# A change to a kernel

A Trainium2 kernel in raw Bass. Each change is traced through the code before it is run; then its result is given, and at the end why.

## The inputs

From the reference program:

~~~python
D_MODEL = 1024
BATCH = 1
SEQ = 1024
DEPTH = 1
DEC_BATCH = 8
DEC_SEQ = 4
PAST_LEN = 8192
PAGE_SIZE = 128
D_MIX = D_MODEL
D_POOL = D_MIX // 4
POOL_WINDOWS = (2, 4, 8, 16)
N_POOL_GROUPS = len(POOL_WINDOWS)
POOL_GW = D_POOL // N_POOL_GROUPS
POOL_BUF = max(POOL_WINDOWS) - 1
D_SSM = D_MIX - D_POOL
SSM_HEADDIM = 64
SSM_HEADS = D_SSM // SSM_HEADDIM
SSM_GROUPS = 2
SSM_HPG = SSM_HEADS // SSM_GROUPS
SSM_STATE = 128
CONV_W = 4
CONV_DIM = D_SSM + 2 * SSM_GROUPS * SSM_STATE
CHUNK = 128
D_IN = D_POOL + D_SSM + CONV_DIM + SSM_HEADS
N_MEM = 256
MEM_HEADS = 4
MEM_HD = D_MODEL // MEM_HEADS
D_FF = 2816
EPS = 1e-6
kernel_name = 'hybrid_pool_ssd_macaron_decode_step'
~~~

The reference program's inputs, by name, type and shape:

~~~text
x_prompt: float32 [1, 1024, 1024]
x_sample: float32 [8, 4, 1024]
mem_prompt: float32 [1, 256, 1024]
cache_mem_k: float32 [1, 8, 256, 4, 256]
cache_mem_v: float32 [1, 8, 256, 4, 256]
state_pool: float32 [1, 8, 15, 256]
state_conv: float32 [1, 8, 3, 1280]
state_ssm: float32 [1, 8, 12, 64, 128]
g_ffn1: float32 [1, 1024]
w1_gate: float32 [1, 1024, 2816]
w1_up: float32 [1, 1024, 2816]
w1_down: float32 [1, 2816, 1024]
g_mix: float32 [1, 1024]
w_in: float32 [1, 1024, 2316]
conv_w: float32 [1, 4, 1280]
conv_b: float32 [1, 1280]
dt_bias: float32 [1, 12]
a_log: float32 [1, 12]
d_skip: float32 [1, 12]
ssm_norm: float32 [1, 768]
w_pool: float32 [1, 4, 64, 64]
pool_scale: float32 [1, 256]
w_out: float32 [1, 1024, 1024]
g_mem: float32 [1, 1024]
w_mem_k: float32 [1, 1024, 1024]
w_mem_v: float32 [1, 1024, 1024]
g_xq: float32 [1, 1024]
w_xq: float32 [1, 1024, 1024]
w_xo: float32 [1, 1024, 1024]
g_ffn2: float32 [1, 1024]
w2_gate: float32 [1, 1024, 2816]
w2_up: float32 [1, 1024, 2816]
w2_down: float32 [1, 2816, 1024]
g_final: float32 [1024]
~~~

## The kernel

This version passes the check below. Parts that the changes do not touch are left out, as marked.

~~~python
from contextlib import ExitStack
import concourse.bass as bass
from concourse import mybir
F32 = mybir.dt.float32
F32R = mybir.dt.float32r
I32 = mybir.dt.int32
ALU = mybir.AluOpType
ACT = mybir.ActivationFunctionType
AX = mybir.AxisListType
P = 128
D = 1024
KT = D // P
SEQ = 1024
# ... lines 14 to 16 left out
T = SEQ + NS
# ... lines 18 to 24 left out
D_POOL, D_SSM, CONV_DIM, HEADS, HD, ST = 256, 768, 1280, 12, 64, 128
HG = HEADS // 2
CH = SEQ // P
Y_MID = (1, 3, 5)
YT = D_SSM // P
# ... lines 30 to 38 left out
U_F1, U_IN, U_MEM, U_KV, U_OUT, U_XQ, U_XO, U_F2 = 0, 66, 84, 86, 102, 110, 118, 126
# ... lines 40 to 44 left out
def wait(eng, sem, value):
    if not (isinstance(value, int) and value <= 0):
        eng.wait_ge(sem, value)
def cols(n):
    return slice(n * TN, (n + 1) * TN)
def bc(ap, shape):
    return ap.to_broadcast(shape)
def build(nc, A, O):
    ctx = ExitStack()
    with ctx:
# ... lines 55 to 130 left out
        xs = sb("xs", "MID", 4 * T * 4, [P, YT, T])
# ... lines 132 to 152 left out
        dsk = sb("dsk", "HH", 0, [P, YT, HD])
        xdt = [sb("xdt0", "HH", 7168, [P, HEADS, HD]), sb("xdt1", "HH", 4096, [P, HEADS, HD])]
        btok = [sb("btok0", "HH", 22528, [P, 2, P]), sb("btok1", "HH", 2048, [P, 2, P])]
        sm = [sb("sm0", "HH", 23552, [P, 2, P]), sb("sm1", "HH", 3072, [P, 2, P])]
        xde = [sb("xde0", "HL", 20736, [P, HEADS, HD]), sb("xde1", "RB", 0, [P, HEADS, HD])]
        dec = [sb("dec0", "HH", 24576, [P, HEADS, P]), sb("dec1", "HH", 10240, [P, HEADS, P]),
               sb("dec2", "HL", 8448, [P, HEADS, P])]
        eacsT = sb("eacsT", "HH", 28672, [CH * HEADS, P])
        cea = [sb("cea0", "HL", 14592, [P, HEADS, P]), sb("cea1", "HH", 16384, [P, HEADS, P])]
        hT = sb("hT", "HH", 30720, [P, HEADS * HD])
# ... lines 163 to 208 left out
        bank = [ctx.enter_context(nc.psum_tensor(f"bank{i}", [P, 512], F32)) for i in range(8)]
# ... lines 210 to 229 left out
        dve_c = sem("dve_c")
# ... lines 231 to 246 left out
        t1, t1_ev, ud_ready, seg_ready, e_done, sc_ready, sm_done = (
            sem("t1"), sem("t1_ev"), sem("ud_ready"), sem("seg_ready"), sem("e_done"), sem("sc_ready"),
            sem("sm_done"))
        wg_ready, xd_ready, yd_ready, yo_ready, st_ready, yc_done, hc_ready, h_upd, yt_ready, y_ev, g_done = (
            sem("wg_ready"), sem("xd_ready"), sem("yd_ready"), sem("yo_ready"), sem("st_ready"), sem("yc_done"),
            sem("hc_ready"), sem("h_upd"), sem("yt_ready"), sem("y_ev"), sem("g_done"))
        s_hout = sem("s_hout")
        acs_c, c_ready, xe_ready, h0_sc, c_sum = (sem("acs_c"), sem("c_ready"), sem("xe_ready"),
# ... lines 255 to 275 left out
        wv = {n: kview(n) for n in ("w1_gate", "w1_up", "w1_down", "w2_gate", "w2_up", "w2_down", "w_in", "w_out",
# ... lines 277 to 283 left out
        def chunk(q):
            ch, M = (8, NS) if q == 0 else (q - 1, P)
            return ch, M, slice(ch * P, ch * P + M)
# ... lines 287 to 306 left out
        def slot_of(w):
            return (0, 1, 4, 5)[(w - U_KV) % 4] if U_KV <= w < U_OUT else w % 6
# ... lines 309 to 312 left out
        def x_bank(half):
            return bank[(4, 5, 7)[half % 3]]
        block = ctx.enter_context(nc.Block())
        def wait_slot(eng, w, i):
            if isinstance(i, int):
                w, i = w + 6 * i, 0
                if U_KV <= w < U_OUT:
# ... lines 320 to 325 left out
                if U_OUT <= w < U_OUT + 6:
                    k = w - U_OUT
# ... lines 328 to 335 left out
                if U_OUT <= w < U_F2:
                    group, second = divmod((w - U_OUT) // 2, 2)
# ... lines 338 to 349 left out
        def _(eng):
            def unit(u, src, i=None):
                w = u if i is None else u + 6 * i
                wait(eng, w_ready, w - 1)
                dst = raws[ring(u)][:, :].rearrange("p (a b) -> p a b", a=src.shape[1])
                eng.dma_start(dst, src).then_inc(w_dma[ring(u)], 16)
# ... lines 356 to 364 left out
            def ffn_unit(u0, name, i, j):
                kind = ("gate", "up", "gate", "up", "down", "down")[j]
                view = wv[f"{name}_{kind}"]
# ... lines 368 to 372 left out
                unit(u0 + j, src, i)
# ... lines 374 to 399 left out
            for k in range(4):
                unit(U_IN + k, wv["w_in"][:, :, IN_BLOCKS[k] * P:(IN_BLOCKS[k] + 1) * P])
# ... lines 402 to 404 left out
            eng.dma_start(wdt[:, :, :], wv["w_in"][:, :, 2304:2316]).then_inc(s_wdt, 16)
# ... lines 406 to 413 left out
            for k in range(4, 6):
                unit(U_IN + k, wv["w_in"][:, :, IN_BLOCKS[k] * P:(IN_BLOCKS[k] + 1) * P])
# ... lines 416 to 419 left out
            def tail_out(m):
                eng.wait_ge(tail_c, m + 1)
                s = m % 2
                if m < 10:
                    c = slice(m * P, (m + 1) * P)
# ... lines 425 to 427 left out
                else:
                    c = slice((m - 10) * P, (m - 9) * P)
# ... lines 430 to 433 left out
            unit(U_IN + 6, wv["w_in"][:, :, IN_BLOCKS[6] * P:(IN_BLOCKS[6] + 1) * P])
            for k in range(7, 18):
                unit(U_IN + k, wv["w_in"][:, :, IN_BLOCKS[k] * P:(IN_BLOCKS[k] + 1) * P])
# ... lines 437 to 440 left out
            for t in range(2):
                unit(U_MEM + t, mp[:, t:t + 1, :])
            tail_out(10)
            tail_out(11)
            def kv_unit(j):
                half, k = j // 4 % 2, j % 4 * 2
                unit(U_KV + j, wv[("w_mem_k", "w_mem_v")[j // 8]][:, k:k + 2, 512 * half:512 * half + 512])
# ... lines 448 to 455 left out
            def dec_load(q_):
                eng.dma_start(dec[(q_ - 1) % 3][:, :, :].rearrange("p h l -> p (h l)"),
                              acs_row.rearrange("r l -> (r l)")[HEADS * P * (q_ - 1):HEADS * P * q_].partition_broadcast(P))\
                   .then_inc(s_x[(q_ - 1) % 3], 16)
            def cea_load(q_):
                eng.dma_start(cea[q_ % 2][:, :, :].rearrange("p h l -> p (h l)"),
# ... lines 462 to 490 left out
            for k in range(2):
                unit(U_OUT + k, wv["w_out"][:, :, k * P:(k + 1) * P])
# ... lines 493 to 495 left out
            dec_load(2)
            eng.wait_ge(s_h0[0], 48)
            cea_load(2)
            kv_out(3)
            for j in range(YT):
                eng.wait_ge(s_h0n, YT + j + 1)
                eng.dma_start(h0_out.rearrange("p (b j) n -> p b j n", j=YT)[:, 4:8, j, :], h0[:, 4:8, j, :])\
# ... lines 503 to 522 stand in the diff
            eng.wait_ge(c_sum, CH + 1)
            eng.dma_start(x[:, 0:YT, cols(2)], x_spill[:, 0:YT, cols(2)]).then_inc(s_back[2], 16)
            for k in (6, 7):
                unit(U_OUT + k, wv["w_out"][:, :, k * P:(k + 1) * P])
            eng.wait_ge(po_lo, NT)
            eng.dma_start(x[:, YT:KT, :], x_spill[:, YT:KT, :]).then_inc(s_brow, 16)
            for k in range(4):
                unit(U_XQ + k, wv["w_xq"][:, :, k * P:(k + 1) * P])
# ... lines 531 to 533 left out
            for k in range(4, 8):
                unit(U_XQ + k, wv["w_xq"][:, :, k * P:(k + 1) * P])
# ... lines 536 to 545 left out
            for k in range(4):
                unit(U_XO + k, wv["w_xo"][:, :, k * P:(k + 1) * P])
# ... lines 548 to 559 left out
            for k in range(4, 6):
                unit(U_XO + k, wv["w_xo"][:, :, k * P:(k + 1) * P])
# ... lines 562 to 565 left out
            for k in (6, 7):
                unit(U_XO + k, wv["w_xo"][:, :, k * P:(k + 1) * P])
# ... lines 568 to 586 left out
        def _(eng):
# ... lines 588 to 626 left out
            xh = xb[:, 0:D_SSM].rearrange("p (h d) -> p h d", d=HD)
            eng.wait_ge(t1_ev, 2)
            eng.tensor_tensor(xdt_s[:, :, :], xh, bc(dt_[0:NS, 8, :].unsqueeze(2), [NS, HEADS, HD]), ALU.mult).then_inc(xd_ready, 1)
            eng.tensor_tensor(xde_s[:, :, :], xh, bc(dedt[0:NS, 8, :].unsqueeze(2), [NS, HEADS, HD]), ALU.mult).then_inc(xd_ready, 1)
# ... lines 631 to 633 left out
            for b in range(NB):
                eng.wait_ge(s_h0t, 2 * b + 2)
                eng.tensor_tensor(h0[:, b, :, :], h0[:, b, :, :], bc(ea_s[:, :, NS + b].unsqueeze(2), [P, YT, ST]), ALU.mult)\
                   .then_inc(h0_sc, 1)
            eng.wait_ge(y_ev, 1)
            smp = slice(SEQ, T)
            eng.tensor_tensor(xs[:, :, smp], xs[:, :, smp], z[:, :, smp], ALU.mult).then_inc(g_done, 1)
            def end_weight(q_):
                eng.wait_ge(xd_ready, 2 + q_)
                wait(eng, st_ready, q_ - 2)
                if q_ == 1:
# ... lines 645 to 650 stand in the diff
                a = z[:, :, chunk(q_)[2]]
                eng.wait_ge(r_sq, 11 + q_ + 1)
                link(eng.tensor_tensor(a[:, 0:3, :], a[:, 0:3, :], a[:, 3:6, :], ALU.add))
                link(eng.tensor_tensor(a[:, 0, :], a[:, 0, :], a[:, 1, :], ALU.add))
                eng.tensor_tensor(a[:, 0, :], a[:, 0, :], a[:, 2, :], ALU.add).then_inc(g_done, 1)
            end_weight(1)
            end_weight(2)
            for q_ in range(2, CH + 1):
                eng.wait_ge(h_upd, q_ - 1)
                eng.tensor_tensor(hc[:, :].rearrange("p (h d) -> p h d", d=HD),
                                  hT[:, :].rearrange("p (h d) -> p h d", d=HD),
                                  bc(cd[:, q_ - 1, :].unsqueeze(2), [P, HEADS, HD]), ALU.mult).then_inc(hc_ready, 1)
                if q_ < CH:
                    end_weight(q_ + 1)
            add_squares(CH - 1)
            add_squares(CH)
# ... lines 667 to 689 left out
        def _(eng):
            c = [0]
            def hi_unit(u0, j, i):
                w = u0 + j
                if isinstance(i, int) and w + 6 * i >= U_END:
                    return
                wait_slot(eng, w, i)
                eng.wait_ge(w_dma[ring(w)], 48 * i + ring_count(w))
                eng.activation(w_hi[:, slot_of(w), :], raws[ring(w)][:, :], ACT.Copy).then_inc(w_hid, 1)
            def hi_pair(w):
                hi_unit(w, 0, 0)
                hi_unit(w, 1, 0)
# ... lines 702 to 705 left out
            def norm_sq(v, n, src):
                wait(eng, n_st, stat_index(v, n))
# ... lines 708 to 711 left out
            def x_evac(t):
                M = P if t < 8 else NS
# ... lines 714 to 716 left out
            def r_square(t):
                M = P if t < 8 else NS
                wait(eng, r_sq, t)
# ... lines 720 to 722 left out
            def ffn_turn(f, i, t):
# ... lines 724 to 728 left out
                wait(eng, f_d, 264 * f + 24 * i - 24 + 8 * (n + 1))
                eng.activation(mid_hi[:, stage, cols(n)], prod[:, t % 2, :], ACT.Copy).then_inc(f_mh, 1)
            def ffn(u0, f, i):
                for t in range(6):
                    ffn_turn(f, i, t)
                    if t == 0:
                        hi_unit(u0, 4, i)
                        hi_unit(u0, 5, i)
                    if t >= 4:
                        hi_unit(u0, 2 * t - 2, i)
                        hi_unit(u0, 2 * t - 1, i)
            def ffn_last_split(u0, f, v, base_, g):
# ... lines 741 to 746 left out
                for t in range(4):
                    ffn_turn(f, i, t)
                    if t == 0:
                        hi_unit(u0, 4, i)
                        hi_unit(u0, 5, i)
                split(0)
                ffn_turn(f, i, 4)
                hi_unit(u0, 6, i)
                hi_unit(u0, 7, i)
                ffn_turn(f, i, 5)
                hi_unit(u0, 8, i)
                hi_unit(u0, 9, i)
                split(1)
                split(2)
            def ffn_last_rows(u0, f, base_):
                i = CHUNKS - 1
                for t in range(4):
                    ffn_turn(f, i, t)
                    if t == 0:
                        hi_unit(u0, 4, i)
                        hi_unit(u0, 5, i)
# ... lines 768 to 789 left out
            hi_unit(U_F1, 0, 0)
            for k in range(4):
                norm_hi(0, k, x, G1)
            hi_unit(U_F1, 1, 0)
# ... lines 794 to 798 left out
            hi_unit(U_F1, 2, 0)
            r_square(1)
            hi_unit(U_F1, 3, 0)
# ... lines 802 to 813 left out
            hi_unit(U_F1, 4, 0)
            hi_unit(U_F1, 5, 0)
# ... lines 816 to 830 left out
            for t in (4, 5):
                ffn_turn(0, 0, t)
                hi_unit(U_F1, 2 * t - 2, 0)
                hi_unit(U_F1, 2 * t - 1, 0)
# ... lines 835 to 847 left out
            def conv_tap(m):
                pc = pre[m % 2]
                ps = pc[:, 3 + SEQ:].rearrange("p (b t) -> p b t", t=7)
                d = xs[:, m, :] if m < 6 else bcT[:, m - 6, :]
# ... lines 852 to 858 left out
            for pair in range(9):
# ... lines 860 to 876 left out
                for n in range(NT):
# ... lines 878 to 890 left out
                    if n == 1 and 1 <= pair <= 5:
                        for m in (2 * pair - 2, 2 * pair - 1):
                            eng.wait_ge(conv_done, m + 1)
                            d = xs[:, m, :] if m < 6 else bcT[:, m - 6, :]
                            eng.activation(d, d, ACT.Silu).then_inc(xbc_ready, 1)
            def kv_evict(hv):
# ... lines 897 to 900 left out
                wait(eng, s_kvout, 16 * hv)
                for t in range(2):
                    eng.activation(kst[:, t, :], bank[6 + t][:, :], ACT.Copy, scale=nrm[:, 1, t:t + 1]).then_inc(kv_ev, 1)
            hi_unit(U_KV, 2, 0)
# ... lines 905 to 909 left out
            hi_unit(U_KV, 3, 0)
            hi_unit(U_KV, 4, 0)
# ... lines 912 to 927 left out
            hi_unit(U_KV, 5, 0)
# ... lines 929 to 932 left out
            eng.activation(ew[:, 0:HEADS * NS], bank[3][0:NS, 0:HEADS * NS], ACT.Exp).then_inc(e_done, 1)
            for j in (6, 7, 8):
                hi_unit(U_KV, j, 0)
            def decays_half(q_, g):
                d_ = dec[(q_ - 1) % 3]
                if g == 0:
                    eng.wait_ge(s_x[(q_ - 1) % 3], 32 + 16 * ((q_ - 1) // 3 + 1))
                for h in range(HG * g, HG * g + HG):
                    ins = eng.activation(d_[:, h, :], d_[:, h, :], ACT.Relu, bias=acs[:, q_ - 1, h:h + 1], scale=-1.0)
                link(ins)
                eng.activation(d_[:, HG * g:HG * g + HG, :], d_[:, HG * g:HG * g + HG, :], ACT.Exp, scale=-1.0).then_inc(e_done, 1)
            for b in range(NB):
                eng.wait_ge(s_h0t, 2 * b + 1)
                wait(eng, yo_ready, b - 1)
# ... lines 947 to 949 left out
                if b < 7:
                    hi_unit(U_KV, 9 + b, 0)
                if b == 3:
                    kv_evict(2)
                if b == 6:
                    eng.wait_ge(acs_c, 2)
                    eng.wait_ge(s_h0x, 2)
                    for j in range(YT):
                        for e in range(2):
                            half = slice(64 * e, 64 * e + 64)
                            ins = eng.activation(dsk[half, j, :], ident[half, half], ACT.Copy, scale=dskip[half, j:j + 1])
                    link(ins)
                    hi_unit(U_OUT, 0, 0)
            decays_half(1, 0)
            hi_unit(U_OUT, 1, 0)
            eng.wait_ge(yo_ready, NB)
            eng.activation(yb[:, :], bank[2][:, 0:3 * HD], ACT.Copy).then_inc(yc_done, 1)
            kv_evict(3)
            def decays(q_):
                decays_half(q_, 0)
                decays_half(q_, 1)
            def take_b(q_):
                eng.wait_ge(xd_ready, 2 + q_)
                wait(eng, st_ready, q_ - 2)
                if q_ == 2:
                    eng.wait_ge(s_h0st, 2 * YT)
                eng.activation(btok[q_ % 2][:, :, :].rearrange("p g n -> p (g n)"), bank[1][:, 256:512], ACT.Copy).then_inc(t1_ev, 1)
            def y_square(q_):
                M, tok = chunk(q_)[1:]
                eng.wait_ge(y_ev, q_ + 1)
# ... lines 980 to 994 stand in the diff
            pool_hi(0)
            for k in range(YT):
                if k == YT - 1:
                    eng.wait_ge(s_ho, 1)
                norm_hi(0, k, xs, GSSM, off=2)
            y_square(CH)
            eng.activation(hout[:, 0:4, :].rearrange("p j n -> p (j n)"), bank[7][:, :], ACT.Copy)
            eng.activation(hout[:, 4:6, :].rearrange("p j n -> p (j n)"), bank[6][:, 0:256], ACT.Copy)\
               .then_inc(s_hoc, 1)
            for n in (1, 2):
                pool_hi(n)
                for k in range(YT):
                    norm_hi(n, k, xs, GSSM, off=2)
# ... lines 1008 to 1015 left out
            for pair in range(3):
                hi_pair(U_OUT + 4 + 2 * pair)
# ... lines 1018 to 1028 left out
            def att_exp(i):
                t, h = divmod(i, MH)
                eng.wait_ge(a_m, 2 * t + h // 2 + 1)
                wait(eng, a_t, i - 1)
# ... lines 1033 to 1037 left out
            for i in range(NHT):
                if i + 2 < NHT:
                    att_exp(i + 2)
                if i < 2 * NB:
                    for g in (i % 2 * 2, i % 2 * 2 + 1):
                        eng.wait_ge(b_t, 4 * (i // 2) + g + 1)
                        if g == 0:
                            wait(eng, b_s, i // 2)
# ... lines 1046 to 1068 left out
            def y_out(t):
                M = P if t < 8 else NS
# ... lines 1071 to 1076 left out
        def _(eng):
# ... lines 1078 to 1095 left out
            def w_split(u, i=0):
                w = u + 6 * i
                if isinstance(w, int) and w >= U_END:
                    return
                eng.wait_ge(w_hid, w + 1)
                eng.tensor_tensor(w_lo[:, slot_of(u), :], raws[ring(u)][:, :], w_hi[:, slot_of(u), :].bitcast(F32), ALU.subtract)\
                   .then_inc(w_ready, 1)
            def w_pair(w):
                w_split(w)
                w_split(w + 1)
            def norm_rs(v, n):
                w, sl = stat_index(v, n), slice(3 * n, 3 * n + 3)
# ... lines 1108 to 1125 left out
            def x_evac(t):
                M = P if t < 8 else NS
# ... lines 1128 to 1130 left out
            def x_stats(g):
                sl = slice(3 * g, 3 * g + 3)
                eng.wait_ge(r_sq, 3 * g + 3)
                wait(eng, x_bc, g)
# ... lines 1135 to 1148 left out
            def ffn_gate(f, i, t):
                gi, n = 66 * f + t + 6 * i, TURNS[t][1]
                eng.wait_ge(f_g, gi + 1)
                wait(eng, f_p, gi - 1)
                eng.tensor_tensor(gate[:, t % 2, :], bank[t % 2][:, 0:TN], rb[:, cols(n)], ALU.mult).then_inc(f_gs, 1)
            def ffn_up(f, i, t):
                gi, n = 66 * f + t + 6 * i, TURNS[t][1]
                eng.wait_ge(f_u, gi + 1)
                wait(eng, f_ml, gi - 1)
# ... lines 1158 to 1173 left out
            def ffn_head(u0, f, i):
                w_split(u0 + 2, i)
                w_split(u0 + 3, i)
# ... lines 1177 to 1181 left out
                w_split(u0 + 4, i)
                w_split(u0 + 5, i)
# ... lines 1184 to 1187 left out
            def ffn_tail(u0, f, i, low=None):
# ... lines 1189 to 1196 left out
                w_split(u0 + 6, i)
                ffn_gate(f, i, 5)
                ffn_mid(f, i, 4)
                w_split(u0 + 7, i)
# ... lines 1201 to 1331 left out
            def evict_dt(c_):
                a, w_ = DT_TILES[c_]
                eng.wait_ge(dt_raw, c_ + 1)
                wait(eng, dt_ready, c_ - 1)
# ... lines 1336 to 1349 left out
            w_split(U_F1 + 8, last)
            w_split(U_F1 + 9, last)
# ... lines 1352 to 1359 left out
            w_pair(U_IN + 4)
# ... lines 1361 to 1368 left out
            def conv(m):
# ... lines 1370 to 1373 left out
                d = xs[:, m, :] if m < 6 else bcT[:, m - 6, :]
                ds_ = d[:, SEQ:T].rearrange("p (b t) -> p b t", t=SL)
                for k in range(1, 4):
# ... lines 1377 to 1379 left out
                    ins = eng.scalar_tensor_tensor(out=ds_, in0=ps[:, :, k:k + SL], scalar=wk, in1=ds_,
# ... lines 1381 to 1394 left out
            for pair in range(1, 6):
# ... lines 1396 to 1409 left out
                w_pair(U_IN + 4 + 2 * pair)
# ... lines 1411 to 1414 left out
            for i in range(2):
# ... lines 1416 to 1437 left out
                for half, wn in ((0, WINDOWS[2 * i]), (1, WINDOWS[2 * i + 1])):
                    r = slice(64 * half, 64 * half + 64)
                    s = (win_a, win_b)[half]
# ... lines 1441 to 1444 left out
                if i == 0:
                    evict_in(6, 1, 0)
                    w_pair(U_IN + 16)
# ... lines 1448 to 1450 left out
            def mem_low(t):
                eng.wait_ge(w_hid, U_MEM + t + 1)
                for k in range(KT):
                    tk = slice(t * P, (t + 1) * P)
# ... lines 1455 to 1461 left out
            for n in range(NT):
# ... lines 1463 to 1466 left out
                if n == 1:
                    w_pair(U_KV)
# ... lines 1469 to 1477 left out
            link(eng.tensor_tensor(raw[:, 0:8, :], bank[4][:, 0:np_].rearrange("p (c h) -> p c h", h=HEADS),
                                   bc(dtb[:, :, :], [P, 8, HEADS]), ALU.add))
# ... lines 1480 to 1483 left out
            w_split(U_KV + 2)
# ... lines 1485 to 1491 left out
            w_split(U_KV + 3)
# ... lines 1493 to 1500 left out
            link(eng.scalar_tensor_tensor(out=dta[:, :, :], in0=dt_[:, :, :], scalar=-1.0,
                                          in1=bc(expa[:, :, :], [P, NTT, HEADS]), op0=ALU.mult, op1=ALU.mult))
            link(eng.tensor_copy(dtab[:, :, :], bc(dta[0:NS, 8, :].unsqueeze(2), [NS, HEADS, HD])))
            eng.sem_inc(s_decd, 1)
            w_split(U_KV + 4)
# ... lines 1506 to 1512 left out
            def take_x(q_):
                o = q_ % 2
                by_dt = lambda a, b: bc(dt_[:, q_ - 1, a:b].unsqueeze(2), [P, b - a, HD])
# ... lines 1516 to 1524 left out
                link(eng.tensor_tensor(xdt[o][:, 0:8, :], bank[0][:, :].rearrange("p (h d) -> p h d", d=HD), by_dt(0, 8), ALU.mult))
                eng.wait_ge(t1, 2 * q_ + 2)
                link(eng.tensor_tensor(xdt[o][:, 8:12, :], bank[1][:, 0:256].rearrange("p (h d) -> p h d", d=HD), by_dt(8, 12),
                                       ALU.mult))
                eng.sem_inc(xd_ready, 1)
            def mask_scores(q_):
                eng.wait_ge(sc_ready, q_ + 1)
# ... lines 1532 to 1542 stand in the diff
                    c3 = cea[q_ % 2][:, g * HG:(g + 1) * HG, :]
                    eng.tensor_tensor(c3, c3, bc(bcT[:, 2 + g, (q_ - 1) * P:q_ * P].unsqueeze(1), [P, HG, P]), ALU.mult)\
                       .then_inc(c_ready, 1)
            def gate_chunk(q_):
                tok = chunk(q_)[2]
                a, b = (bank[i] for i in y_pair(q_))
                eng.wait_ge(yd_ready, q_ + 1)
                link(eng.tensor_tensor(xs[:, 0:4, tok], a[:, :].rearrange("p (j l) -> p j l", j=4), z[:, 0:4, tok], ALU.mult))
                link(eng.tensor_tensor(xs[:, 4:6, tok], b[:, 0:256].rearrange("p (j l) -> p j l", j=2), z[:, 4:6, tok], ALU.mult))
                eng.sem_inc(y_ev, 1)
            def update_state(q_):
                tail_ = bank[y_pair(q_ + 1)[1]][:, 256:512]
                eng.wait_ge(st_ready, q_)
                if q_ > 1:
                    eng.wait_ge(hc_ready, q_ - 1)
                    link(eng.tensor_tensor(hT[:, 0:512], hc[:, 0:512], bank[7][:, :], ALU.add))
                    link(eng.tensor_tensor(hT[:, 512:768], hc[:, 512:768], tail_, ALU.add))
                else:
                    link(eng.tensor_copy(hT[:, 0:512], bank[7][:, :]))
                    link(eng.tensor_copy(hT[:, 512:768], tail_))
                eng.sem_inc(h_upd, 1)
# ... lines 1564 to 1574 left out
            eng.tensor_tensor(ud[:, 0:HEADS * NS].rearrange("p (h l) -> p h l", h=HEADS), bc(tri.unsqueeze(1), [NS, HEADS, NS]),
                              bc(dta[0:NS, 8, :].unsqueeze(2), [NS, HEADS, NS]), ALU.mult).then_inc(ud_ready, 1)
            w_split(U_KV + 5)
            w_split(U_KV + 6)
            tok = slice(SEQ, T)
            eng.wait_ge(sc_ready, 1)
            link(eng.tensor_tensor(sm_s[:, 0:2 * NS].rearrange("p (g l) -> p g l", g=2),
                                   bank[0][0:NS, 0:2 * NS].rearrange("p (g l) -> p g l", g=2),
                                   bc(tri.unsqueeze(1), [NS, 2, NS]), ALU.mult))
            eng.sem_inc(sm_done, 1)
            for g in range(2):
                eng.wait_ge(e_done, 1)
                e3 = ew[:, g * HG * NS:(g + 1) * HG * NS].rearrange("p (h l) -> p h l", h=HG)
                eng.tensor_tensor(e3, e3, bc(sm_s[:, g * NS:(g + 1) * NS].unsqueeze(1), [NS, HG, NS]), ALU.mult)\
                   .then_inc(wg_ready, 1)
# ... lines 1590 to 1594 left out
            w_pair(U_KV + 7)
            eng.wait_ge(yt_ready, 1)
            for j in range(YT):
                ins = eng.scalar_tensor_tensor(out=xs[:, j, tok], in0=xs[:, j, tok], scalar=dskip[:, j:j + 1],
                                               in1=bank[5][:, NS * j:NS * j + NS], op0=ALU.mult, op1=ALU.add)
            link(ins)
            for g in range(2):
                eng.tensor_tensor(bx[:, g, :, :],
                                  bc(xb[:, D_SSM + P * g:D_SSM + P * g + P].unsqueeze(1), [NS, NB, P]),
                                  bc(up_s[:, NS:NS + NB].unsqueeze(2), [NS, NB, P]), ALU.mult).then_inc(s_h0x, 1)
            def add_state(i):
                half, j = i // YT, i % YT
                bs = slice(4 * half, 4 * half + 4)
                eng.wait_ge(s_h0st, i + 1)
                eng.wait_ge(h0_sc, 4 * half + 4)
                eng.tensor_tensor(h0[:, bs, j, :], h0[:, bs, j, :],
                                  bx_bank(i)[:, :].rearrange("p (b n) -> p b n", b=4), ALU.add).then_inc(s_h0n, 1)
            for b in range(NB):
                eng.wait_ge(s_h0t, 2 * b + 2)
                wait(eng, yo_ready, b - 1)
# ... lines 1615 to 1619 left out
                if b < 7:
                    w_split(U_KV + 9 + b)
                if b >= 4:
                    add_state(2 * (b - 4))
            w_pair(U_OUT)
            eng.wait_ge(yt_ready, 2)
            t3 = hT[:, 0:YT * NS].rearrange("p (j t) -> p j t", j=YT)
            for c_, q_, p0, p1, x_ in ((192, 0, 0, P, 0), (320, 1, 0, P, 2), (0, 0, 0, HD, 1), (0, 1, HD, P, 1)):
                ins = eng.tensor_tensor(t3[p0:p1, x_:YT:3, :],
                                        bank[2][p0:p1, c_:c_ + P].rearrange("p (g h t) -> p g h t", g=2, h=2)[:, :, q_, :],
                                        ea_s[p0:p1, x_:YT:3, 0:NS], ALU.mult)
            link(ins)
            link(eng.tensor_tensor(xs[:, :, tok], xs[:, :, tok], t3, ALU.add))
            eng.sem_inc(y_ev, 1)
            take_x(1)
            for i in range(7, 2 * YT):
# ... lines 1636 to 1655 stand in the diff
                                  ALU.subtract).then_inc(po_lo, 1)
            def y_diag(g):
                eng.wait_ge(x_bc, 6 + g)
                for c_ in range(3):
                    eng.tensor_scalar(diag[:, c_ * P:(c_ + 1) * P], ident[:, :], nrm[:, 1, 3 * g + c_:3 * g + c_ + 1], None,
                                      ALU.mult).then_inc(x_dg, 1)
            def y_factors(g):
                a, b = 3 * P * g, min(3 * P * (g + 1), T)
# ... lines 1664 to 1667 left out
            for k in range(YT):
                norm_lo(2, 0, k, xs, GSSM, off=2)
            pool_low(1)
            for k in range(YT):
                norm_lo(2, 1, k, xs, GSSM, off=2)
            eng.wait_ge(c_sum, CH + 1)
# ... lines 1674 to 1711 left out
            for k in range(YT):
                norm_lo(2, 2, k, xs, GSSM, off=2)
            for m in range(2, 4):
                add_pair(4 + m, m, 1)
            w_pair(U_OUT + 4)
            for m in range(4):
                add_pair(8 + m, m, 2)
            w_pair(U_OUT + 6)
            for m in range(4):
                add_pair(12 + m, 4 + m, 0)
            w_pair(U_XQ)
# ... lines 1723 to 1738 left out
            w_pair(U_XQ + 2)
# ... lines 1740 to 1756 left out
            w_pair(U_XQ + 4)
# ... lines 1758 to 1764 left out
            for nq in range(8, 24):
                evict_q(nq)
                if nq in (11, 13, 22):
                    w_pair(U_XQ + 6 + 2 * (11, 13, 22).index(nq))
# ... lines 1769 to 1790 left out
            def att_lo(i):
                eng.wait_ge(a_oh, i + 1)
                t, h = divmod(i, MH)
                tk = slice(t * P, (t + 1) * P)
# ... lines 1795 to 1811 left out
            for i in range(NHT):
# ... lines 1813 to 1816 left out
                wait(eng, a_o, i - 1)
# ... lines 1818 to 1825 left out
            for d_ in range(2):
                ins = eng.tensor_tensor(by_half(h_lo)[:, :, d_, :], bank[7][:, P * d_:P * d_ + P].rearrange("p (h t) -> p h t", h=MH),
                                        by_half(h_hi)[:, :, d_, :].bitcast(F32), ALU.subtract)
            ins.then_inc(a_ol, 1)
            w_pair(U_XO + 4)
# ... lines 1831 to 1833 left out
            w_pair(U_XO + 6)
            for m in range(4):
                add_out(12 + m, 4 + m, 0)
            w_pair(U_F2)
# ... lines 1838 to 1855 left out
            w_pair(U_F2 + 2)
# ... lines 1857 to 1865 left out
            w_split(U_F2 + 4)
            w_split(U_F2 + 5)
# ... lines 1868 to 1881 left out
            def y_out(t):
                M = P if t < 8 else NS
# ... lines 1884 to 1932 left out
        def _(eng):
# ... lines 1934 to 1949 left out
            def x_turn(t):
                M = P if t < 8 else NS
                eng.wait_ge(s_x[t % 5], 16 * (t // 5 + 1))
                for half in (2 * t, 2 * t + 1):
                    if half >= 3:
                        eng.wait_ge((tr_act, tr_dve)[(half - 3) % 2], (half - 3) // 2 + 1)
# ... lines 1956 to 1960 left out
            def x_spread(g):
                eng.wait_ge(x_dg, 3 * g + 3)
                wait(eng, x_rb, g)
                for c_ in range(3):
                    M = P if 3 * g + c_ < 8 else NS
# ... lines 1966 to 1974 left out
            def ffn_half(u0, f, i, t, what, v=None):
# ... lines 1976 to 1978 left out
                wait(eng, (f_gs, f_us)[what], gi - 1)
# ... lines 1980 to 1990 left out
            def ffn_down(u0, f, i, n, between=None):
                eng.wait_ge(f_ml, 66 * f + 2 * (n + 1) + 6 * i)
                for m in range(KT):
                    dl = 8 * n + m
                    wait(eng, f_x, FXB[f] + dl + 24 * i - 2)
# ... lines 1996 to 2017 left out
            def ffn_first(u0, f, v):
                eng.wait_ge(w_ready, u0 + 2)
                wait(eng, f_x, FXB[f])
# ... lines 2021 to 2084 left out
            def project(w, n, v=None):
                s = w % 6
                if U_OUT <= w < U_XQ:
                    j = pj[0] - 54
                    wait(eng, p_pfree, j - 1)
                    if j == 0:
                        eng.wait_ge(y_ev, CH + 1)
# ... lines 2092 to 2098 left out
                wait(eng, p_free, pj[0] - 3)
# ... lines 2100 to 2109 left out
            def tail_turn(m):
# ... lines 2111 to 2113 left out
                wait(eng, tail_c, m // 2 * 2)
# ... lines 2115 to 2128 left out
            def dt_turn(c_):
                eng.wait_ge(dt_copied, c_ + 1)
                a, w_ = DT_TILES[c_]
                for t in range(a // P, (a + w_ + P - 1) // P):
                    M = min(P, T - t * P)
# ... lines 2134 to 2136 left out
            def pool_means():
                eng.wait_ge(s_wpool, 64)
                mean = (ue[0], win_a)
                for i in range(2):
                    eng.wait_ge(pmix, i + 1)
                    for n in range(NT):
                        g = 3 * i + n
                        wait(eng, po_hi, g - 1)
# ... lines 2145 to 2165 left out
            def kv_half(j, kk):
                hv, s = j // 4, slot_of(U_KV + j)
                if kk == 0:
                    eng.wait_ge(w_ready, U_KV + j + 1)
                    if j % 4 == 0:
                        wait(eng, kv_ev, 2 * hv)
                k, wc = j % 4 * 2 + kk, slice(512 * kk, 512 * kk + 512)
                for t in range(2):
                    ms = slice(t * P, (t + 1) * P)
# ... lines 2175 to 2181 left out
            def key_turn(h):
                eng.wait_ge(kv_ev, 2 * h + 2)
                for p_ in range(2):
                    wait(eng, kt_copied, p_ + 1 if h else 0)
# ... lines 2186 to 2249 left out
            def turn_x(q_):
                ch, M, tok = chunk(q_)
# ... lines 2252 to 2257 left out
                for j in range(8):
                    src = xs[:, j, tok] if j < 6 else bcT[:, j - 6, tok]
# ... lines 2260 to 2262 left out
            def scores_bc(q_):
                ch, M, tok = chunk(q_)
# ... lines 2265 to 2270 left out
                for g in range(2):
                    mm = eng.matmul(bank[2 if q_ else 0][0:M, M * g:M * g + M], bcT[:, g, tok], bcT[:, 2 + g, tok], start=True,
# ... lines 2273 to 2284 left out
            tok = slice(SEQ, T)
            eng.wait_ge(e_done, 1)
            eng.wait_ge(xd_ready, 1)
            for h in range(HEADS):
                if h % HG == 0:
                    eng.wait_ge(wg_ready, h // HG + 1)
                mm = eng.matmul(y_bank(h // HG)[0:NS, HD * (h % HG):HD * (h % HG) + HD], ew[:, NS * h:NS * h + NS],
# ... lines 2292 to 2300 left out
            def turn_state(b):
# ... lines 2302 to 2304 left out
                wait(eng, s_h0a, b - 1)
                wait(eng, s_h0d, b - 1)
# ... lines 2307 to 2311 left out
            def new_state(i):
                half, j = i // YT, i % YT
# ... lines 2314 to 2316 left out
                wait(eng, s_h0n, i if i <= YT else i - 2)
                eng.matmul(bx_bank(i)[:, :], xde_s[:, 2 * j:2 * j + 2, :].rearrange("p a b -> p (a b)"),
                           bx[:, j // 3, 4 * half:4 * half + 4, :].rearrange("p a b -> p (a b)"), start=True,
                           stop=True).then_inc(s_h0st, 1)
            turn_state(0)
            for b in range(NB):
# ... lines 2323 to 2337 left out
                for g in range(2):
                    for half in range(2):
                        c_, p_ = 384 * g + 192 * half, NS * (2 * g + half)
# ... lines 2341 to 2349 left out
            for p_, a in ((0, P), (HD, 0)):
                mm = eng.matmul(bank[2][p_:p_ + HD, 0:P], yb[:, a:a + HD], ident[:, :], start=True, stop=True)
# ... lines 2352 to 2360 left out
                    scores_bc(1)
            def chunk_y(q_):
                a, b = (bank[i] for i in y_pair(q_))
                tok = chunk(q_)[2]
                wait(eng, y_ev, q_ - 1)
                if q_ < 3:
                    eng.wait_ge(s_h0n, 2 * YT)
                if q_ == 1:
# ... lines 2369 to 2390 stand in the diff
                eng.wait_ge(xe_ready, q_)
                eng.wait_ge(t1_ev, 2 + q_)
                wait(eng, h_upd, q_ - 1)
                wait(eng, y_ev, q_)
                x_ = xde[q_ % 2][:, :, :].rearrange("p h d -> p (h d)")
                eng.matmul(bank[7][:, 0:384], btok[q_ % 2][:, 0, :], x_[:, 0:384], start=True, stop=True)
                eng.matmul(bank[7][:, 384:512], btok[q_ % 2][:, 1, :], x_[:, 384:512], start=True, stop=True)
                eng.matmul(tail_, btok[q_ % 2][:, 1, :], x_[:, 512:768], start=True, stop=True).then_inc(st_ready, 1)
            def chunk_sums(q_):
                ch, M, tok = chunk(q_)
                added = q_ > CH - 2
                if added:
                    eng.wait_ge(g_done, 1 + q_ - (CH - 2))
# ... lines 2404 to 2406 left out
                for j in range(nj):
                    mm = eng.matmul(bank[2][0:M, 480 + ch:481 + ch], z[:, j, tok], ones[:, 0:1], start=j == 0, stop=j == nj - 1)
# ... lines 2409 to 2411 left out
            for q_ in range(1, CH + 1):
                chunk_y(q_)
                chunk_state(q_)
                if q_ + 2 <= CH:
                    turn_x(q_ + 2)
                eng.wait_ge(sm_done, min(q_ + 2, CH + 1))
                if q_ >= 2:
                    chunk_sums(q_ - 2)
                if q_ + 2 <= CH:
                    scores_bc(q_ + 2)
            eng.wait_ge(h_upd, CH)
            for j in range(YT):
                o = bank[7][:, P * j:P * j + P] if j < 4 else bank[6][:, P * (j - 4):P * (j - 4) + P]
                mm = eng.transpose(o, hT[:, P * j:P * j + P], ident[:, :])
            mm.then_inc(s_ho, 1)
            def y_spread(g):
# ... lines 2428 to 2431 left out
                for c_ in range(3):
                    M = P if 3 * g + c_ < 8 else NS
# ... lines 2434 to 2436 left out
            def project_all(u0, first=None, last=None):
                for group in range(2):
                    for n in range(NT):
                        for four in range(4):
# ... lines 2441 to 2444 left out
                            if group == 0 and n == 0 and first == 2:
                                if four == 0:
                                    chunk_sums(CH - 1)
                                    chunk_sums(CH)
# ... lines 2449 to 2458 left out
            project_all(U_OUT, first=2, last=3)
# ... lines 2460 to 2462 left out
            def scores(t, hb):
                wait(eng, a_e, MH * (t - 1) + 2 * hb + 2)
# ... lines 2465 to 2470 left out
            def values(i):
                t, h = divmod(i, MH)
                eng.wait_ge(a_c, i + 1)
                wait(eng, a_ol, i - 1)
# ... lines 2475 to 2480 left out
            def turn_p(i):
                eng.wait_ge(a_n, i + 1)
                wait(eng, a_c, i if i < 20 else i - 1)
# ... lines 2484 to 2489 left out
            def sample_turn(b, g):
                if g == 0:
                    eng.wait_ge(s_kr[b % 2], 16 * (b // 2 + 1))
                wait(eng, b_ta, 4 * b + g - 1)
# ... lines 2494 to 2550 left out
            def y_half(t, h):
                M = P if t < 8 else NS
# ... lines 2553 to 2570 left out
            def y_stat(group):
                for c_, t in enumerate((range(5), range(5, 9))[group]):
                    M = P if t < 8 else NS
# ... lines 2574 to 2613 left out
def kernel(**inputs):
# ... lines 2615 to 2619 left out
    arrays, ins, outs = {}, {}, {}
    for name in _INS:
        a = _np.ascontiguousarray(inputs[name])
        arrays[f"in_{name}_dram"] = a
        ins[name] = nc.dram_tensor(f"in_{name}_dram", a.shape, _mybir.dt.from_np(a.dtype), kind="ExternalInput").ap()
    for name, shape in _OUTS:
        outs[name] = nc.dram_tensor(f"out_{name}_dram", shape, _mybir.dt.float32, kind="ExternalOutput").ap()
# ... lines 2627 to 2629 left out
~~~

## The check

Each version is built for the chip and then run in the instruction-level simulator with its race detector on. The run must end, and the outputs must be finite and agree with the reference within bounds. A version can fail by a data race, a semaphore race, a deadlock, NaN or inf, wrong values, a read of memory that it has not written, or a refusal by the build. The simulator fills memory that was never written with NaN and refuses most reads of bytes that still belong to an earlier tile.

## Change 1, to the kernel above

~~~diff
--- before.py
+++ after.py
@@ -503,20 +503,20 @@
                    .then_inc(s_h0o, 16)
                 if j == 1:
                     dec_load(3)
-            for k in (2, 3):
-                unit(U_OUT + k, wv["w_out"][:, :, k * P:(k + 1) * P])
             for q_ in range(2, CH):
                 eng.wait_ge(yd_ready, q_)
                 eng.wait_ge(c_ready, 2 * (q_ - 1))
                 cea_load(q_ + 1)
                 if q_ + 2 <= CH:
                     dec_load(q_ + 2)
-                if q_ == 6:
-                    for k in (4, 5):
+                if q_ == 4:
+                    for k in (2, 3):
                         unit(U_OUT + k, wv["w_out"][:, :, k * P:(k + 1) * P])
             for n in range(2):
                 eng.wait_ge(c_sum, (4, 7)[n])
                 eng.dma_start(x[:, 0:YT, cols(n)], x_spill[:, 0:YT, cols(n)]).then_inc(s_back[n], 16)
+            for k in (4, 5):
+                unit(U_OUT + k, wv["w_out"][:, :, k * P:(k + 1) * P])
             eng.wait_ge(s_hoc, 1)
             eng.dma_start(O["ssm_prompt"].rearrange("l a (j e) d n -> (e d) (l a j) n", e=2), hout[:, :, :])\
                .then_inc(s_hout, 16)
@@ -645,6 +645,7 @@
                     eng.wait_ge(s_kvout, 64)
                 if q_ == 2:
                     eng.wait_ge(s_h0o, 16 * YT)
+                wait(eng, c_ready, 2 * (q_ - 1))
                 eng.tensor_tensor(xde[q_ % 2][:, :, :], xdt[q_ % 2][:, :, :],
                                   bc(dedt[:, q_ - 1, :].unsqueeze(2), [P, HEADS, HD]), ALU.mult).then_inc(xe_ready, 1)
             def add_squares(q_):
@@ -980,15 +981,15 @@
                 if q_ == 0:
                     eng.wait_ge(g_done, 1)
                 eng.activation(z[:, :, tok], xs[:, :, tok], ACT.Square).then_inc(r_sq, 1)
+            decays_half(1, 1)
             take_b(1)
-            decays_half(1, 1)
             for q_ in range(1, CH + 1):
                 if q_ < CH:
                     decays(q_ + 1)
                     take_b(q_ + 1)
                 y_square(q_ - 1)
-                if q_ in (2, 4):
-                    hi_unit(U_OUT, q_ // 2 + 1, 0)
+                if q_ in (5, 6):
+                    hi_unit(U_OUT, q_ - 3, 0)
             def pool_hi(n):
                 eng.activation(h_hi[:, 0:2, cols(n)], pool_out[:, :, cols(n)], ACT.Copy).then_inc(po_hi, 1)
             eng.wait_ge(st_ready, CH)
@@ -1532,11 +1533,13 @@
                 link(eng.tensor_tensor(sm[q_ % 2][:, :, :], bank[2][:, 0:256].rearrange("p (g l) -> p g l", g=2),
                                        bc(upper[:, :].unsqueeze(1), [P, 2, P]), ALU.mult))
                 eng.sem_inc(sm_done, 1)
+            def weigh_half(q_, g):
+                eng.wait_ge(e_done, 2 * q_ + g)
+                e3 = dec[(q_ - 1) % 3][:, g * HG:(g + 1) * HG, :]
+                eng.tensor_tensor(e3, e3, bc(sm[q_ % 2][:, g, :].unsqueeze(1), [P, HG, P]), ALU.mult).then_inc(wg_ready, 1)
             def weigh(q_):
-                for g in range(2):
-                    eng.wait_ge(e_done, 2 * q_ + g)
-                    e3 = dec[(q_ - 1) % 3][:, g * HG:(g + 1) * HG, :]
-                    eng.tensor_tensor(e3, e3, bc(sm[q_ % 2][:, g, :].unsqueeze(1), [P, HG, P]), ALU.mult).then_inc(wg_ready, 1)
+                weigh_half(q_, 0)
+                weigh_half(q_, 1)
             def scale_c(q_):
                 eng.wait_ge(s_x[3], 32 + 16 * (q_ - 1))
                 for g in range(2):
@@ -1636,20 +1639,21 @@
                 add_state(i)
                 if i == 8:
                     mask_scores(1)
-            weigh(1)
+                if i in (8, 9):
+                    weigh_half(1, i - 8)
             take_x(2)
             mask_scores(2)
             for q_ in range(1, CH + 1):
                 if q_ < CH:
                     weigh(q_ + 1)
                     scale_c(q_ + 1)
+                if q_ == CH:
+                    w_pair(U_OUT + 2)
                 gate_chunk(q_)
                 update_state(q_)
                 if q_ + 2 <= CH:
                     take_x(q_ + 2)
                     mask_scores(q_ + 2)
-                if q_ in (2, 4):
-                    w_split(U_OUT + q_ // 2 + 1)
             def pool_low(n):
                 eng.wait_ge(po_hi, 7 + n)
                 eng.tensor_tensor(h_lo[:, 0:2, cols(n)], pool_out[:, :, cols(n)], h_hi[:, 0:2, cols(n)].bitcast(F32),
@@ -2369,22 +2373,24 @@
                     eng.wait_ge(kv_ev, 8)
                     eng.wait_ge(e_done, 3)
                 eng.wait_ge(xd_ready, 2 + q_)
-                wait(eng, h_upd, q_ - 1)
-                for j in range(YT):
-                    o = a[:, P * j:P * j + P] if j < 4 else b[:, P * (j - 4):P * (j - 4) + P]
-                    heads = [(2 * j + e, o[64 * e:64 * e + 64, :]) for e in range(2)]
-                    for e in range(2):
-                        half = slice(64 * e, 64 * e + 64)
-                        eng.matmul(o[half, :], dsk[half, j, :], xs[half, j, tok], start=True, stop=False)
-                    if j % 3 == 0:
-                        eng.wait_ge(wg_ready, 2 * q_ + j // 3 + 1)
-                    for h, oh in heads:
-                        mm = eng.matmul(oh, xdt[q_ % 2][:, h, :], dec[(q_ - 1) % 3][:, h, :], start=False, stop=q_ == 1)
-                    if q_ > 1:
-                        if j % 3 == 0:
-                            eng.wait_ge(c_ready, 2 * (q_ - 2) + j // 3 + 1)
-                        for h, oh in heads:
-                            mm = eng.matmul(oh, hT[:, HD * h:HD * h + HD], cea[q_ % 2][:, h, :], start=False, stop=True)
+                outs, ends = [], (6, 7, 10, 11)
+                for h0_, h1_ in ((0, 8), (8, HEADS)):
+                    if h0_:
+                        wait(eng, h_upd, q_ - 1)
+                    for h in range(h0_, h1_):
+                        j, half = h // 2, slice(64 * (h % 2), 64 * (h % 2) + 64)
+                        outs.append(a[half, P * j:P * j + P] if j < 4 else b[half, P * (j - 4):P * (j - 4) + P])
+                        eng.matmul(outs[h], dsk[half, j, :], xs[half, j, tok], start=j in (0, 4), stop=False)
+                    for h in range(h0_, h1_):
+                        if h % HG == 0:
+                            eng.wait_ge(wg_ready, 2 * q_ + h // HG + 1)
+                        mm = eng.matmul(outs[h], xdt[q_ % 2][:, h, :], dec[(q_ - 1) % 3][:, h, :], start=False,
+                                        stop=q_ == 1 and h in ends)
+                if q_ > 1:
+                    for h in range(HEADS):
+                        if h % HG == 0:
+                            eng.wait_ge(c_ready, 2 * (q_ - 2) + h // HG + 1)
+                        mm = eng.matmul(outs[h], hT[:, HD * h:HD * h + HD], cea[q_ % 2][:, h, :], start=False, stop=h in ends)
                 mm.then_inc(yd_ready, 1)
             def chunk_state(q_):
                 tail_ = bank[y_pair(q_ + 1)[1]][:, 256:512]
~~~

### Trace

1. Hunks in the diff's order.
 - SP: `unit(U_OUT + 2)` and `+ 3` move from before the loop into the trip `q_ == 4`. Units 4 and 5 move from `q_ == 6` to after the two `x_spill` reloads.
 - GpSimd: `end_weight` gains `wait(eng, c_ready, 2 * (q_ - 1))`.
 - ACT: `decays_half(1, 1)` goes ahead of `take_b(1)`. `hi_unit` for U_OUT+2 and +3 moves from trips 2 and 4 to trips 5 and 6.
 - DVE: `weigh` is split into `weigh_half`, whose two q=1 halves move into the `add_state` loop at i = 8 and 9. The splits of U_OUT+2 and +3 become `w_pair(U_OUT + 2)` at q = 8.
 - PE: `chunk_y` is reordered into heads 0-7 (bank a), then the `h_upd` wait, then heads 8-11 (bank b), then all `hT` matmuls. `start` and `stop` become one per bank and half.

2. Weight units: can SP, ACT and DVE lock? U_OUT = 102, so the units are 104 to 107. `unit` waits `w_ready` for w-1.
 - Units 104 and 105 need 103 and 104. `w_pair(U_OUT)` is issued on DVE before `take_x(1)`, so both are met well before SP's trip 4, which itself needs `yd_ready` 4.
 - ACT trip 5 runs `hi_unit(U_OUT, 2, 0)` and trip 6 runs `hi_unit(U_OUT, 3, 0)`, each on a DMA issued in SP trip 4.
 - DVE `w_pair` at q = 8 needs `w_hid` 105 and 106. ACT reaches trip 6's unit after `y_square(5)`, which needs `y_ev` 6, that is `gate_chunk(5)`, already behind DVE.
 - Units 106 and 107 need `w_ready` 105 and 106, and these come from that same `w_pair`.
 The chain is acyclic.

3. What stands ahead of units 4 and 5 on SP? `eng.wait_ge(c_sum, (4, 7)[n])` precedes them. PE's trip q calls `chunk_sums(q_ - 2)`, so trip 8 does sum 6, the seventh, and `c_sum` 7 does not need units 106 or 107. The next SP wait, `s_hoc`, comes from ACT after `st_ready` CH and `s_ho`, with no use of those units printed. ACT's `hi_pair(U_OUT + 4)` and DVE's `w_pair(U_OUT + 4)` come after these. `wait_slot`'s U_OUT branch is left out. Both calls for 104 and 105 now sit later on ACT than before, after everything that used to precede them.

4. GpSimd's new wait: is it a deadlock?
 - q=1 gives value 0 and `wait` skips it.
 - q=2 needs `c_ready` 2, from `scale_c(2)` in DVE's trip 1, before `gate_chunk(1)`. That needs `cea_load(2)` on SP, issued before the SP loop. It does not need `xe_ready` 2.
 - q=3 runs in GpSimd's loop trip 2, after `hc_ready` 1 is given. It needs `c_ready` 4 from DVE trip 2: `weigh(3)` needs `e_done` 7, which ACT's `decays(3)` gives, and `scale_c(3)` needs `cea_load(3)`, which needs `yd_ready` 2 and `c_ready` 2. None of these needs `xe_ready` 3.
 - q=8 needs 14, from DVE trip 7 before its `update_state(7)`. `hc_ready` 6 for that update came before `end_weight(8)`: `hc` for q_=7 is issued first.
 PE's `chunk_y(q)` already waits `c_ready` 2(q-1) before `chunk_state(q)` uses `xde`, so no new cycle arises. DVE alone increments `c_ready` in the printed lines, so no other increment can meet the wait.

5. `weigh_half(1, g)` inside the i loop, i = 7..11. At i = 8, `add_state(8)` makes `s_h0n` 9, `mask_scores(1)` writes `sm[1]`, and `weigh_half(1, 0)` waits `e_done` 2. At i = 9, `add_state(9)` makes `s_h0n` 10 and the wait is `e_done` 3.
 - Could PE be held by DVE stopping here? `new_state(i)` waits `s_h0n` at i-2 for i above 6, so `new_state(11)` needs 9. It is free.
 - ACT before `decays_half(1, 1)` waits `yo_ready` NB and runs `kv_evict(3)`. Unit U_KV+15 was split in the b loop at b = 6. PE's order of the last `kv_half` calls and `kv_evict`'s first waits are left out.
 - With the new ACT order, `take_b(1)` (`xd_ready` 3) no longer stands ahead of the exponentials, which shortens that path.

6. Is `sm[1]` settled for the read straight after? `mask_scores` passes its op through `link(...)` before the `sem_inc`. The Trainium skill's VectorE page warns that a same-engine read after write needs a semaphore. `link`'s body is left out, but `mask_scores(2)` is followed directly by `weigh(2)`, the same adjacency with the same `link`. `dec[0]` is ordered by `e_done` per half, and ACT's two halves touch disjoint heads. This leaves no new hazard in the printed lines.

7. `chunk_y` flags. h=0 and h=1 both have j=0, so `start=True` goes to rows 0-63 and rows 64-127 of bank a. By the Trainium skill's PSUM page a start clears the bits of the whole bank over the quadrants written, so h=0 clears quadrants 0 and 1, and h=1 clears 2 and 3. Then h=2..7 with `start=False` find clear bits and overwrite with the dsk product. The `xdt` matmuls follow all eight dsk matmuls and accumulate. Previously each head had its own start, which cleared bits after a neighbour had finished; now no start comes after a partial sum in that bank. h=8 and 9 do the same for bank b.

8. Stops: `ends` is 6, 7, 10 and 11, the last head of each bank and half. For q=1, h=6 and 7 stop in the first group, and 10 and 11 in the second. For q=2, all stops fall in the `hT` loop, in ascending order. The last `mm` is h=11 and carries `yd_ready`; the skill says matmuls complete in program order. `wg_ready` is waited at h=0 and h=6, both before h=8, and `c_ready` at h=0 and 6 of the final loop.

9. Moving `h_upd`: which accesses lost its cover? For q=2, heads 0-7 write bank a with `h_upd` 1 possibly unmet. Meanwhile `update_state(1)` reads bank 7 and `bank[y_pair(2)[1]][:, 256:512]`, which is bank b, not a. Bank b's first write follows `wait(eng, h_upd, q_ - 1)`, so the bank conflict on b is closed. The start at h=8 also follows that read. Bank a's last reader was `gate_chunk(q-2)` in the middle trips, covered by `wait(eng, y_ev, q_ - 1)`. For q=2, `y_ev` 1 and `s_h0n` 12 stand in front. `y_pair`'s numbers are left out; that a differs from bank 7 is implied by the two being used side by side in `update_state` and `chunk_state`.

10. Reads moved with it: `hT` is read only in the final loop, after the `h_upd` wait. DVE overwrites `hT` in `update_state(q)`, issued after `gate_chunk(q)` with its `yd_ready` q+1. `xs` is overwritten by the same `gate_chunk`. `xdt` slots are refilled by `take_x(q+2)`, later still. `cea_load(q+1)` waits `yd_ready` q, so `chunk_y(q-1)` is finished. Operand shapes are unchanged: K=64 dsk tiles with 64-row outputs, and K=128 for the rest.

11. Weighing: no fault has been followed to failure. The riskiest new access is PE writing bank a while DVE still reads the previous state. It is closed by the tail lying in `y_pair(q_ + 1)[1]` and by `wait(eng, h_upd, q_ - 1)` before head 8. Second is DVE stopping at i = 9, which `new_state`'s `i - 2` makes safe as far as the printed lines reach. The forecast is that the version passes, with the left-out `kv_half` placement and `y_pair` as the remaining doubt.

Verdict before the run: it passes the check (chance of passing: 86 in 100).

### Result

The version passed the check. It also gave the right result on a Trainium2 chip.

## Why change 1 passed

A near version failed with a data race:

~~~text
PsumBankConflict: PSUM bank conflict (core 0): DVE READ(bank4) and the earlier PE WRITE(bank4) both use PSUM bank 4, partitions 0-31, and nothing orders them: the earlier instruction is PE instruction #6688 and engine DVE is only synchronized with PE instructions through #6667.
Prior Instruction I-9737 :  PE Matmult out=[dt.float32@bank4_set+128:[[512, 64], [1, 128]]] in=[dt.float32@xs_107_set+5408:[[6336, 64], [1, 128]], dt.float32@dsk_120_set+320:[[384, 64], [1, 64]]] start_tensor_calc=False stop_tensor_calc=False tile_size=(64, 64) tile_position=(0, 0) 
[cut]
~~~

From that version to this one:

~~~diff
--- before.py
+++ after.py
@@ -2375,15 +2375,17 @@
                 eng.wait_ge(xd_ready, 2 + q_)
                 outs, ends = [], (6, 7, 10, 11)
-                for h in range(HEADS):
-                    j, half = h // 2, slice(64 * (h % 2), 64 * (h % 2) + 64)
-                    outs.append(a[half, P * j:P * j + P] if j < 4 else b[half, P * (j - 4):P * (j - 4) + P])
-                    eng.matmul(outs[h], dsk[half, j, :], xs[half, j, tok], start=j in (0, 4), stop=False)
-                for h in range(HEADS):
-                    if h % HG == 0:
-                        eng.wait_ge(wg_ready, 2 * q_ + h // HG + 1)
-                    mm = eng.matmul(outs[h], xdt[q_ % 2][:, h, :], dec[(q_ - 1) % 3][:, h, :], start=False,
-                                    stop=q_ == 1 and h in ends)
+                for h0_, h1_ in ((0, 8), (8, HEADS)):
+                    if h0_:
+                        wait(eng, h_upd, q_ - 1)
+                    for h in range(h0_, h1_):
+                        j, half = h // 2, slice(64 * (h % 2), 64 * (h % 2) + 64)
+                        outs.append(a[half, P * j:P * j + P] if j < 4 else b[half, P * (j - 4):P * (j - 4) + P])
+                        eng.matmul(outs[h], dsk[half, j, :], xs[half, j, tok], start=j in (0, 4), stop=False)
+                    for h in range(h0_, h1_):
+                        if h % HG == 0:
+                            eng.wait_ge(wg_ready, 2 * q_ + h // HG + 1)
+                        mm = eng.matmul(outs[h], xdt[q_ % 2][:, h, :], dec[(q_ - 1) % 3][:, h, :], start=False,
+                                        stop=q_ == 1 and h in ends)
                 if q_ > 1:
-                    eng.wait_ge(h_upd, q_ - 1)
                     for h in range(HEADS):
                         if h % HG == 0:
~~~

The reordered `chunk_y` could most easily have broken at bank b. `update_state(q_)` reads the state tail from `bank[y_pair(q_ + 1)[1]][:, 256:512]`, and the next chunk's PE trip writes columns 0 to 255 of that same bank.

What keeps it right is `wait(eng, h_upd, q_ - 1)`, taken when `h0_` is 8, before head 8's first write to bank b. `update_state` raises `h_upd` only after reading the tail.

In the near version `eng.wait_ge(h_upd, q_ - 1)` stood after all dsk and `xdt` matmuls. The message's PE write decodes as follows: dsk offset 320 is 5*64, so j=5. xs offset 5408 is 5*1056+128, so `tok` starts at 128 and q is 2. Output offset 128 on the lower 64 partitions is head 10. The message names only the bank and the partitions of the DVE read. By this output `y_pair(2)[1]` is bank 4, the bank of `update_state(1)`'s tail read; `gate_chunk(2)` reads it too, but waits for `yd_ready` 3, which comes after this write. In the printed lines the tail read is thus the one left unordered.

The rule comes from the message and the PSUM page: two engines on one bank and quadrant must be ordered, disjoint columns included. Heads 0-7 write only bank a, so they may run earlier.

The merged starts also hold by that page: each bank and half is cleared once, before any sum there. The near version on a chip: not run.

The trace in hindsight. The forecast was right. Step 9 decided it: it named the tail read in `update_state(1)`, bank b, and the wait before head 8, which is the near version's fault.

Three steps are worded falsely. Step 7's "no start comes after a partial sum in that bank" holds only within each half: head 1's start follows head 0's product in the same bank, in other quadrants. Step 10 says "`hT` is read only in the final loop"; GpSimd also reads it for `hc`, and PE's closing transposes read it. Within `chunk_y` the claim holds, and its conclusion stands.

Step 6 rests on the left-out body of `link`. Steps 2, 3 and 5 lean on left-out parts of `wait_slot`, the `c_sum` increment and the `kv_half` placement. Step 9 gives a false reason for a differing from bank 7: `update_state` and `chunk_state` use bank 7 beside `y_pair(q_ + 1)[1]`, which is bank b, and do not name a. The numbers of `y_pair` are left out, so that point is not shown by those lines. The pass settles these doubts for the simulator.

To carry over. When matmuls are moved ahead of a semaphore wait, check which PSUM banks that wait protected from another engine's read, disjoint columns included, and whether the first write to each such bank still follows it.
